# Small early writes to the output interleaved with the input loads on the sync queue

A Trainium2 kernel in Tile, reviewed for correctness before it was run.

## The reference

~~~python
import numpy as np
def setup_inputs():
    batch, seq_len, in_dim, out_dim = 16, 2048, 256, 256
    rank = 16
    return {
        "x": np.random.randn(batch, seq_len, in_dim).astype(np.float32),
        "W": np.random.randn(in_dim, out_dim).astype(np.float32) * 0.02,
        "lora_A": np.random.randn(in_dim, rank).astype(np.float32) * 0.02,
        "lora_B": np.random.randn(rank, out_dim).astype(np.float32) * 0.02,
        "lora_E": np.random.randn(rank).astype(np.float32),
        "scale": np.float32(1.0),
    }
def reference(x: np.ndarray, W: np.ndarray, lora_A: np.ndarray, lora_B: np.ndarray,
              lora_E: np.ndarray, scale: float) -> np.ndarray:
    batch, seq_len, in_dim = x.shape
    out_dim = W.shape[1]
    x_flat = x.reshape(-1, in_dim)
    y = x_flat @ W
    lora_out = x_flat @ lora_A
    lora_out = lora_out * lora_E
    lora_out = lora_out @ lora_B
    y = y + scale * lora_out
    return y.reshape(batch, seq_len, out_dim).astype(np.float32)
import numpy as _np_drawn
_drawn = setup_inputs
def setup_inputs():
    _np_drawn.random.seed(8457646)
    return _drawn()
~~~

## The kernel before

This version passed the check below.

~~~python
from contextlib import ExitStack
import concourse.bass as bass
import concourse.tile as tile
from concourse import bass_utils, mybir
from concourse._compat import with_exitstack
BLOCKS = [64, 32, 64, 24, 40, 32]
RING = 184
ORDER = [
    "L8", "W", "L8", "L16", "L16", "L16", "L16", "L16", "L24", "L24", "L16", "L24",
    "S64", "S32",
    "L8", "L16", "L16", "L16", "L16",
    "S64", "S24", "S40", "S32",
]
HOLD, HOLD_STORE = 144, 0
BOTH = (0, 1, 2)
G = 8
H = 4
@with_exitstack
def kernel_body(
    ctx: ExitStack,
    tc: tile.TileContext,
    x: bass.AP,
    W: bass.AP,
    lora_A: bass.AP,
    lora_B: bass.AP,
    lora_E: bass.AP,
    scale: bass.AP,
    out: bass.AP,
):
    nc = tc.nc
    P = 128
    FP32 = mybir.dt.float32
    BF16 = mybir.dt.bfloat16
    x_flat = x.flatten_outer_dims()
    out_flat = out.flatten_outer_dims()
    N, K = x_flat.shape
    M = out_flat.shape[1]
    R = lora_B.shape[0]
    KC = K // P
    ROWS = N // P
    assert K == M and sum(BLOCKS) == ROWS
    const = ctx.enter_context(tc.tile_pool(name="const", bufs=1))
    psum = ctx.enter_context(tc.tile_pool(name="psum", bufs=1, space=bass.MemoryType.PSUM))
    ring = nc.alloc_sbuf_tensor("ring", [P, RING, K], FP32).ap()
    a_sb = const.tile([P, KC, R], FP32, name="a_sb")
    e_sb = const.tile([R, 1], FP32, name="e_sb")
    b_sb = const.tile([R, M], FP32, name="b_sb")
    w_sb = const.tile([P, KC, M], FP32, name="w_sb")
    ident_f = const.tile([P, P], FP32, name="ident_f")
    b_bf = const.tile([R, M], BF16, name="b_bf")
    ate = const.tile([R, KC, P], BF16, name="ate")
    weff = const.tile([P, KC, M], BF16, name="weff")
    xbs = [const.tile([P, G, K], BF16, name=f"xb_{i}") for i in range(2)]
    xts = [const.tile([P, G, P, KC], BF16, name=f"xt_{i}") for i in range(2)]
    pts = [psum.tile([P, G, P], FP32, name=f"pt_{i}") for i in range(2)]
    pys = [psum.tile([P, H, M], FP32, name=f"py_{i}") for i in range(2)]
    ps_at = pys[0][:R, 0:KC, :P]
    ps_aeb = pys[1][:, 0:KC, :]
    queue, at = [], {"L": 0, "S": 0}
    for what in ORDER:
        if what == "W":
            queue.append(("W", 0, 0))
            continue
        kind, rows = what[0], int(what[1:])
        queue.append((kind, at[kind], rows))
        at[kind] += rows
    assert at == {"L": ROWS, "S": ROWS}
    loads = [(f, n) for kind, f, n in queue if kind == "L"]
    stores = [(f, n) for kind, f, n in queue if kind == "S"]
    block_of = [(sum(BLOCKS[:i]), n) for i, n in enumerate(BLOCKS) for _ in range(n)]
    assert all(block_of[f] == block_of[f + n - 1] for f, n in loads + stores)
    assert all(v % G == 0 for piece in loads + stores for v in piece)
    sem = lambda name: tc.alloc_semaphore(name)
    first = [f for f, _ in loads if f < RING]
    s_load = {f: sem(f"load_{f}") for f in first}
    landed = {f: 16 for f in first}
    for f, again in zip(first, [f for f, _ in loads if f >= RING]):
        s_load[again], landed[again] = s_load[f], 32
    s_last = sem("stores")
    s_store = {f: sem(f"store_{f}") for f, _ in stores if f < ROWS - RING}
    n_last = sum(16 for f, _ in stores if f >= ROWS - RING)
    s_in, s_w = sem("s_in"), sem("s_w")
    s_t, s_m, s_c = sem("s_t"), sem("s_m"), sem("s_c")
    k_x, k_t, k_y = ([sem(f"{k}_{i}") for i in range(2)] for k in ("k_x", "k_t", "k_y"))
    s_setup = sem("s_setup")
    def rows_of(flat, f, n):
        first, rows = block_of[f]
        block = flat[first * P:(first + rows) * P, :].rearrange("(p b) k -> p b k", b=rows)
        return block[:, f - first:f - first + n, :]
    def place(f, n):
        return ring[:, f % RING:f % RING + n, :]
    steps = list(range(0, ROWS, G))
    NS = len(steps)
    assert NS % 2 == 0 and RING % G == 0
    def load(f, n):
        return nc.sync.dma_start(out=place(f, n), in_=rows_of(x_flat, f, n)).then_inc(s_load[f], 16)
    early = [
        load(*loads[0]),
        nc.scalar.dma_start(out=a_sb, in_=lora_A.rearrange("(p c) r -> p c r", c=KC)).then_inc(s_in, 16),
    ]
    for dma in early:
        tc.no_tile_sem_insts.add(dma.ins.name)
        tc.add_to_no_dep_group("early", dma.ins)
    fence = nc.sync.nop()
    tc.declare_fence(fence.ins, group="early")
    with tc.tile_critical():
        freed = []
        for kind, f, n in queue[1:]:
            if kind == "W":
                nc.sync.dma_start(
                    out=w_sb, in_=W.rearrange("(p c) m -> p c m", c=KC)
                ).then_inc(s_w, 16)
                nc.sync.dma_start(out=e_sb, in_=lora_E[:, None]).then_inc(s_in, 16)
                nc.sync.dma_start(out=b_sb, in_=lora_B).then_inc(s_in, 16)
            elif kind == "L":
                for g, m in stores:
                    if g < f + n - RING and f - RING < g + m and g not in freed:
                        freed.append(g)
                        nc.sync.wait_ge(s_store[g], 16)
                load(f, n)
            elif kind == "S":
                half = (f + n) // H + 2
                if half <= ROWS // H:
                    nc.sync.wait_ge(s_m, half)
                else:
                    nc.sync.wait_ge(s_c, 1)
                nc.sync.dma_start(out=rows_of(out_flat, f, n), in_=place(f, n)).then_inc(
                    s_store.get(f, s_last), 16
                )
        for k in k_y:
            nc.gpsimd.sem_inc(k, 1)
        nc.gpsimd.memset(ident_f, 0.0).then_inc(s_setup, 1)
        nc.gpsimd.wait_ge(s_setup, 1)
        nc.gpsimd.affine_select(
            out=ident_f,
            in_=ident_f,
            compare_op=mybir.AluOpType.not_equal,
            fill=1.0,
            base=0,
            pattern=[[-1, P]],
            channel_multiplier=1,
        ).then_inc(s_setup, 1)
        seen = []
        def caster(n):
            return nc.gpsimd if n % 2 == 1 and n not in BOTH else nc.vector
        def rounded(n, engine):
            piece = max(f for f in s_load if f <= steps[n])
            waits = [(s_load[piece], landed[piece])]
            if steps[n] >= HOLD:
                waits.append((s_store[HOLD_STORE], 16))
            for sem_, count in waits:
                if (engine, sem_, count) not in seen:
                    seen.append((engine, sem_, count))
                    engine.wait_ge(sem_, count)
            engine.tensor_copy(out=xbs[n % 2], in_=place(steps[n], G)).then_inc(k_x[n % 2], 1)
        for n in range(NS):
            if caster(n) is nc.gpsimd:
                nc.gpsimd.wait_ge(s_t, n - 1)
                rounded(n, nc.gpsimd)
        def copied(n):
            nc.vector.wait_ge(s_t, n + 1)
            nc.vector.tensor_copy(
                out=xts[n % 2].rearrange("p g r c -> p (g r c)"),
                in_=pts[n % 2].rearrange("p g r -> p (g r)").bitcast(BF16),
            ).then_inc(k_t[n % 2], 1)
        nc.vector.wait_ge(s_in, 48)
        nc.vector.tensor_copy(out=b_bf, in_=b_sb)
        nc.vector.wait_ge(s_setup, 3)
        nc.vector.tensor_scalar(
            out=ate,
            in0=ps_at,
            scalar1=e_sb,
            scalar2=float(scale),
            op0=mybir.AluOpType.mult,
            op1=mybir.AluOpType.mult,
        ).then_inc(s_setup, 1)
        rounded(0, nc.vector)
        nc.vector.wait_ge(s_w, 16)
        nc.vector.wait_ge(s_setup, 5)
        nc.vector.tensor_add(out=weff, in0=w_sb, in1=ps_aeb).then_inc(s_setup, 1)
        rounded(1, nc.vector)
        for n in range(NS):
            copied(n)
            if n + 2 < NS and caster(n + 2) is nc.vector:
                rounded(n + 2, nc.vector)
            elif n + 2 == NS:
                nc.vector.sem_inc(k_x[NS % 2], 1)
        for h in range(ROWS // H):
            nc.scalar.wait_ge(s_m, h + 1)
            nc.scalar.copy(out=place(h * H, H), in_=pys[h % 2]).then_inc(k_y[h % 2], 1)
        nc.scalar.drain().then_inc(s_c, 1)
        def take(token):
            nc.tensor.wait_ge(token, 1).then_inc(token, -1)
        def transpose(b, j):
            return nc.tensor.transpose(
                pts[b][:, j, :], xbs[b][:, j, :].bitcast(FP32), ident_f
            )
        def transposes(b):
            take(k_x[b])
            for j in range(G):
                t = transpose(b, j)
            t.then_inc(s_t, 1)
        def products(b):
            take(k_t[b])
            for j in range(G):
                if j % H == 0:
                    take(k_y[j // H])
                for c in range(KC):
                    m = nc.tensor.matmul(
                        pys[j // H][:, j % H, :],
                        xts[b][:, j, :, c],
                        weff[:, c, :],
                        start=(c == 0),
                        stop=(c == KC - 1),
                    )
                if j % H == H - 1:
                    m.then_inc(s_m, 1)
        nc.tensor.wait_ge(s_setup, 2)
        nc.tensor.wait_ge(s_in, 48)
        for c in range(KC):
            t = nc.tensor.transpose(ps_at[:, c, :], a_sb[:, c, :], ident_f)
        t.then_inc(s_setup, 1)
        nc.tensor.wait_ge(s_setup, 4)
        for c in range(KC):
            m = nc.tensor.matmul(ps_aeb[:, c, :], ate[:, c, :], b_bf, start=True, stop=True)
        m.then_inc(s_setup, 1)
        transposes(0)
        nc.tensor.wait_ge(s_setup, 6)
        left = nc.tensor.alloc_register("left")
        nc.tensor.reg_mov(left, NS // 2)
        with nc.tensor.While(left):
            transposes(1)
            products(0)
            transposes(0)
            products(1)
            nc.tensor.reg_sub(left, left, 1)
        total = nc.sync.alloc_register("total")
        nc.sync.reg_mov(total, n_last)
    tc.no_sync_barrier()
    nc.sync.wait_ge(s_last, total).then_inc(s_setup, 1)
_INS = ['x', 'W', 'lora_A', 'lora_B', 'lora_E', 'scale']
_OUTS = [((16, 2048, 256), 'float32')]
_NUMBERS = {'scale': 1.0}
def kernel(**inputs):
    import numpy as _np
    import concourse.bacc as _bacc
    import concourse.tile as _tile
    from concourse import mybir as _mybir
    from concourse.bass_utils import run_bass_kernel_spmd as _run
    nc = _bacc.Bacc("TRN2", target_bir_lowering=False, num_devices=1)
    arrays, args = {}, []
    for name in _INS:
        if name in _NUMBERS:
            args.append(_NUMBERS[name])
            continue
        a = _np.ascontiguousarray(inputs[name])
        if a.dtype.kind in "iu":
            a = a.astype(_np.int64)
        arrays[f"in_{name}_dram"] = a
        args.append(nc.dram_tensor(f"in_{name}_dram", a.shape, _mybir.dt.from_np(a.dtype), kind="ExternalInput").ap())
    for i, (shape, dtype) in enumerate(_OUTS):
        dt = _mybir.dt.from_np(_np.dtype(dtype))
        args.append(nc.dram_tensor(f"out_{i}_dram", shape, dt, kind="ExternalOutput").ap())
    with _tile.TileContext(nc) as tc:
        kernel_body(tc, *args)
    r = _run(nc, [arrays], core_ids=[0])
    got = tuple(r.results[0][f"out_{i}_dram"] for i in range(len(_OUTS)))
    return got[0]
~~~

## The change

The change adds a fourth kind of entry to the sync engine's DMA schedule, a "touch", which stores a few zero words from a constant into the first output block while the input is still loading. Three touches of 4, 8 and 16 partitions are placed between loads, so that the output's write path is exercised before the large stores begin. A new semaphore, `s_touch`, counts their completions. The first real store, which covers the touched words, waits for all of them, so the zeros are always replaced by results.

~~~diff
--- before.py
+++ after.py
@@ -5,9 +5,9 @@
 from concourse._compat import with_exitstack
 BLOCKS = [64, 32, 64, 24, 40, 32]
 RING = 184
 ORDER = [
-    "L8", "W", "L8", "L16", "L16", "L16", "L16", "L16", "L24", "L24", "L16", "L24",
+    "L8", "W", "L8", "L16", "L16", "L16", "T4", "L16", "T8", "L16", "T16", "L24", "L24", "L16", "L24",
     "S64", "S32",
     "L8", "L16", "L16", "L16", "L16",
     "S64", "S24", "S40", "S32",
 ]
@@ -57,10 +57,10 @@
     ps_at = pys[0][:R, 0:KC, :P]
     ps_aeb = pys[1][:, 0:KC, :]
     queue, at = [], {"L": 0, "S": 0}
     for what in ORDER:
-        if what == "W":
-            queue.append(("W", 0, 0))
+        if what[0] in "WT":
+            queue.append((what[0], 0, int(what[1:] or 0)))
             continue
         kind, rows = what[0], int(what[1:])
         queue.append((kind, at[kind], rows))
         at[kind] += rows
@@ -82,8 +82,10 @@
     s_in, s_w = sem("s_in"), sem("s_w")
     s_t, s_m, s_c = sem("s_t"), sem("s_m"), sem("s_c")
     k_x, k_t, k_y = ([sem(f"{k}_{i}") for i in range(2)] for k in ("k_x", "k_t", "k_y"))
     s_setup = sem("s_setup")
+    s_touch = sem("s_touch")
+    n_touch = 16 * sum(kind == "T" for kind, _, _ in queue)
     def rows_of(flat, f, n):
         first, rows = block_of[f]
         block = flat[first * P:(first + rows) * P, :].rearrange("(p b) k -> p b k", b=rows)
         return block[:, f - first:f - first + n, :]
@@ -111,15 +113,24 @@
                     out=w_sb, in_=W.rearrange("(p c) m -> p c m", c=KC)
                 ).then_inc(s_w, 16)
                 nc.sync.dma_start(out=e_sb, in_=lora_E[:, None]).then_inc(s_in, 16)
                 nc.sync.dma_start(out=b_sb, in_=lora_B).then_inc(s_in, 16)
+            elif kind == "T":
+                some = slice(0, P, 1) if n == P else slice(0, 8 * n, 8)
+                nc.sync.dma_start(
+                    out=rows_of(out_flat, 0, 1)[some, 0, 0:1],
+                    in_=nc.const_aps.tensor(0.0, (P, 1), FP32)[some],
+                    allow_slow_non_contiguous=True,
+                ).then_inc(s_touch, 16)
             elif kind == "L":
                 for g, m in stores:
                     if g < f + n - RING and f - RING < g + m and g not in freed:
                         freed.append(g)
                         nc.sync.wait_ge(s_store[g], 16)
                 load(f, n)
             elif kind == "S":
+                if f == 0:
+                    nc.sync.wait_ge(s_touch, n_touch)
                 half = (f + n) // H + 2
                 if half <= ROWS // H:
                     nc.sync.wait_ge(s_m, half)
                 else:
~~~

## The check

The check is the build for the chip, then a run in the instruction-level simulator with its race detector on. The run must end, and the outputs must be finite and agree with the reference within bounds. The ways it can end:

A. it passes
B. a data race: two accesses to the same memory (SBUF, PSUM or DRAM) that nothing orders, a PSUM bank conflict among them
C. a semaphore race: a wait that different increments can meet, or an increment or clear that is not ordered with a wait and can change what the wait sees
D. deadlock or hang: instructions wait on each other for ever, whether the build finds the cycle, the simulator stops, or the run times out
E. NaN or inf turns up in an output or on the way
F. wrong values: finite, but they differ from the reference by more than the check allows
G. a read of memory that was never written or still holds another tile's data, or an access out of bounds
H. the build refuses the kernel: no space, an operand or instruction that the hardware rules do not allow, or a check of the builder such as low-precision accumulation
I. the chip stops the program with an error

## The review, before the run

**Schedule parsing.** `int(what[1:] or 0)` gives 0 for "W" and 4, 8, 16 for the touches. `loads`, `stores` and `at` ignore "T" entries, so the row totals remain 256 and the ring placement does not change. `queue[1:]` still drops only the first L8.

**Touch against the real store.** A touch writes `rows_of(out_flat, 0, 1)[some, 0, 0:1]`. Block 0 has 64 rows per partition, so partition p maps to DRAM row 64p, column 0. Only the store with f = 0 (S64) covers these words. It is preceded on the same engine by `nc.sync.wait_ge(s_touch, n_touch)`. `n_touch` is 16 × 3 = 48, and three DMAs add 16 each. The full count means that all three have landed, so the zeros cannot survive and the wait cannot starve. Later stores go to other rows.

**Semaphore sharing.** Three touches in flight share `s_touch`, but the only wait is for the full sum. `s_in` is already used that way with 48. No decrement or partial wait exists.

**Touch against touch.** This is the place that deserves the least trust. With `slice(0, 8 * n, 8)` the sets are nested:
- T4 writes partitions 0, 8, 16, 24, which are DRAM rows 0, 512, 1024, 1536.
- T8 writes those four again, plus 32 to 56.
- T16 writes those eight again, plus 64 to 120.

All three write column 0 of the same `out` rows. T4 and T8 share four words; T8 and T16 share eight.

Between them the sync engine issues only an L16 each time. The load branch waits only when a store overlaps the ring window, which needs f + n > 184. At the touches the loaded totals are 64, 80 and 96, so no wait is emitted. The first wait on `s_touch` comes after all three have been issued.

Only the issue order on one queue is left. The Trainium skill's page "DMA: Bandwidth & Descriptors" says that an earlier descriptor on the same engine and queue need not have finished writing when a later one completes, and that the completion semaphore is the ordering an author has. By that rule these are unordered write-write pairs in DRAM. Equal values (0.0) make the result harmless, but a detector working on addresses and ordering has no reason to excuse them. The existing code never leans on queue order: reuse of the ring waits on `s_store[g]` although load and store share the queue.

The remaining way to pass is that the detector treats DMAs of one issuing queue as ordered among themselves. No line of the kernel settles that.

**Source operand.** `nc.const_aps.tensor(0.0, (P, 1), FP32)[some]` is a framework constant that the kernel does not write. It should be initialised before the body runs. A step of 8 partitions is in dim 0, the dimension from which a DMA takes its partitions. The largest index is 120, within 128. Source and destination are both [n, 1] FP32, so there is no cast.

**Builder rules.** The single-word rows carry `allow_slow_non_contiguous=True`. The existing `lora_E[:, None]` load already moves one word per partition. A refusal of the stepped constant is possible but unlikely.

**Hang.** The only new wait is on sync, and the touches depend on no compute engine. No cycle arises.

**Compute side.** The ring, the PSUM tiles, `k_x`/`k_t`/`k_y`, `s_m`, the PE loop and the bf16 numerics are untouched. One extra semaphore stays within the 256 on the core, of which some are reserved.

Chances: A 0.34, B 0.56, C 0.02, D 0.01, E 0.005, F 0.01, G 0.02, H 0.03, I 0.005.

Forecast: B

## The result

The version failed with a data race.

~~~text
RaceCondition: Single-core race (core 0)
WRITE(out_0_dram) without proper synchronization with prior op WRITE(out_0_dram) that updates s_touch to 16, but this WRITE only waited on s_touch >= 0. Both are SDMA packets (numbered per (queue, engine) ring, over the whole run, in the order their producers registered them): prior is packets on HWDGE queue of SP (qSPDynamicHW) engines 0,1,2,3 (#8 on engine 0); current is packets on HWDGE queue of SP (qSPDynamicHW) engines 0,1,2,3,4,5,6,7 (#10 on engine 0): same ring (engine 0), but no packet from #8 up to (not including) #10 carries DMB or WB, and a bit on the later packet itself orders noth [cut]
Prior Instruction I-89 :  SP DMACopy out=[dt.float32@out_0_dram_set:[[131072, 4], [1, 1]]] in=[dt.float32@const-float32-0.0_set:[[8, 4], [1, 1]]] queue=qSPDynamicHW mode=Copy oob_is_err=True cce_op=AluOpType.bypass single_packet=False ant_dge_precooked=False  update:S[s_touch]+=16
Current Instruction I-91 :  SP DMACopy out=[dt.float32@out_0_dram_set:[[131072, 8], [1, 1]]] in=[dt.float32@const-float32-0.0_set:[[8, 8], [1, 1]]] queue=qSPDynamicHW mode=Copy oob_is_err=True cce_op=AluOpType.bypass single_packet=False ant_dge_precooked=False  update:S[s_touch]+=16
~~~

## The repair

A later version passed the same check. Against the failing version:

~~~diff
--- before.py
+++ after.py
@@ -115,9 +115,10 @@
                 nc.sync.dma_start(out=e_sb, in_=lora_E[:, None]).then_inc(s_in, 16)
                 nc.sync.dma_start(out=b_sb, in_=lora_B).then_inc(s_in, 16)
             elif kind == "T":
+                at_ = [q for q in queue if q[0] == "T"].index((kind, f, n))
                 some = slice(0, P, 1) if n == P else slice(0, 8 * n, 8)
                 nc.sync.dma_start(
-                    out=rows_of(out_flat, 0, 1)[some, 0, 0:1],
+                    out=rows_of(out_flat, 0, 1)[some, 0, at_:at_ + 1],
                     in_=nc.const_aps.tensor(0.0, (P, 1), FP32)[some],
                     allow_slow_non_contiguous=True,
                 ).then_inc(s_touch, 16)
~~~

## Why

The fault lies in the destination of the touch together with the absence of any wait between touches:

`out=rows_of(out_flat, 0, 1)[some, 0, 0:1],`

The column is always 0, and `some` is `slice(0, 8 * n, 8)` for the three sizes in `ORDER`. T4 takes partitions 0, 8, 16, 24. T8 takes 0, 8, …, 56, and T16 takes 0, 8, …, 120. Block 0 holds 64 rows per partition, so a step of 8 partitions is 8 × 64 × 256 = 131072 elements.

The message shows exactly this. The prior write has `out=[dt.float32@out_0_dram_set:[[131072, 4], [1, 1]]]`, which is T4. The current one has `[[131072, 8], [1, 1]]`, which is T8. Both patterns have the same step, and by the code both start at partition 0, column 0, so the first four words of T8 are the four words of T4.

Nothing orders the two. T4 raises `s_touch` to 16 when it lands, but the only wait on that semaphore is `nc.sync.wait_ge(s_touch, n_touch)` in the "S" branch, which is reached after all three touches have been issued. Between T4 and T8 the queue holds one L16 load. That load meets no wait either: the total loaded goes from 64 to 80, and the ring check needs `f + n` above 184. Hence "this WRITE only waited on s_touch >= 0".

The shared queue does not help. The tool puts T4 on engines 0 to 3 and T8 on engines 0 to 7 of the same SP queue, and says of engine 0: "same ring (engine 0), but no packet from #8 up to (not including) #10 carries DMB or WB". Being earlier on the same ring does not mean having written earlier.

The repair adds

`at_ = [q for q in queue if q[0] == "T"].index((kind, f, n))`

and writes column `at_:at_ + 1`. The three touches have distinct tuples, ("T", 0, 4), ("T", 0, 8) and ("T", 0, 16), so they get columns 0, 1 and 2. Their destinations no longer share a word. This removes the conflict itself; it does not hide it from the checker. All the words still lie in row 0 of the touched partitions of block 0. The S64 store at `f == 0` therefore still overwrites them, behind the unchanged wait for 48.

The partition selection, whose nested sets are half of the overlap, is unchanged. The source constant and the semaphore count are unchanged too and have nothing to do with the fault. The repair does depend on the sizes being different: `index` returns the first match, so two touches of equal size would get the same column and the overlap would return (not run).

The message is cut and names only T4 against T8. By the same arithmetic T8 and T16 share eight words, but no run shows that report. Waiting for the full count of the earlier touches on `s_touch` before each later touch is issued should also order the writes, at the price of stalling the load queue; that is not run.

## On a chip

Probably no harm here: by the code every touch writes 0.0, and the S64 store over those words waits for all 48 increments, so the landing order of the touches cannot reach the result. The missing order is real on the chip, because the Trainium skill's page "DMA: Bandwidth & Descriptors" says that two DMAs on one engine and queue may finish their writes out of order; with different values the shared words could hold either one until the S64 store replaces it. No chip run is shown.

## The review in hindsight

The review found the fault and chose the right letter. The deciding step was to write out the partition sets of the three touches, "T4 and T8 share four words; T8 and T16 share eight", and then to look for a wait between them using the loaded totals 64, 80 and 96 against the ring limit of 184. It then declined to count issue order on one queue as ordering, which is what the tool's remark about DMB and WB confirms.

It also kept the two questions apart: equal values make the result harmless, but they do not order the writes. It left 0.34 on a pass because the detector might have accepted queue order; the kernel's lines could not close that, so the hedge was fair.

## What to carry to other kernels

When small helper DMAs are added to a schedule, write out the exact destination words of each and intersect them with one another, as well as with the large transfer that follows. A wait for the sum of their increments orders them before the later store but not among themselves. DMAs on one queue, even on one ring, are not ordered writes, and equal data does not excuse the pair from the race check; give each its own words, or wait for the earlier DMA's full increment before issuing the next.
